# A change to a kernel

A Trainium2 kernel in raw Bass. Each change is traced through the code before it is run; then its result is given, and at the end why.

## The inputs

From the reference program:

~~~python
D_MODEL = 1024
BATCH = 1
SEQ = 256
DEPTH = 2
CONV_CH = D_MODEL // 2
CONV_WIDTH = 31
DIFF_QK_DIM = 64
DIFF_V_DIM = 2 * DIFF_QK_DIM
DIFF_HEADS = D_MODEL // 256
MOBA_HEAD_DIM = 64
MOBA_HEADS = D_MODEL // 128
MOBA_BLOCK = 256
MOBA_TOPK = 3
MOBA_Q_CHUNK = 32
ATTN_Q_BLOCK = 128
D_FF = 4 * D_MODEL
ROPE_THETA = 10000.0
N_BRANCHES = 3
LN_EPS = 1e-5
NEG = -1e30
DEEPNORM_ALPHA = (2.0 * DEPTH) ** 0.25
DEEPNORM_BETA = (8.0 * DEPTH) ** -0.25
COLS_CONV = 2 * CONV_CH
COLS_DIFF_QK = 2 * DIFF_HEADS * DIFF_QK_DIM
COLS_DIFF_V = DIFF_HEADS * DIFF_V_DIM
COLS_MOBA = MOBA_HEADS * MOBA_HEAD_DIM
COLS_GATE = N_BRANCHES * D_MODEL
IN_COLS = COLS_CONV + 2 * COLS_DIFF_QK + COLS_DIFF_V + 3 * COLS_MOBA + COLS_GATE
DEPTH_2 = 1
N_HEADS = 8
HEAD_DIM = 64
ATTN_WIDTH = N_HEADS * HEAD_DIM
KV_RANK = 128
IDX_HEADS = 8
IDX_DIM = 64
TOPK_MAX = 256
Q_BLOCK = 128
CHUNK = 128
GMLP_GROUPS = 4
GMLP_GROUP_DIM = 128
GMLP_WIDTH = GMLP_GROUPS * GMLP_GROUP_DIM
NUM_BUCKETS = 32
def setup_inputs(seed=0):
    out = dict(first_inputs(seed))
    for name, value in second_inputs(seed + 1).items():
        if name != "x":
            out[name + "_2"] = value
    return out
def setup_inputs(seed=0):
    import zlib
    import numpy as np
    out = dict(_drawn_inputs(seed))
    spreads = {}
    factors = {'b_gate': 5.037,
     'conv_b': 4.14,
     'conv_ln_g': 10.295,
     'conv_ln_b': 4.185,
     'lam_q1': 5.681,
     'lam_k1': 2.8,
     'lam_q2': 3.899,
     'lam_k2': 5.542,
     'diff_subln_g': 4.717,
     'b_ff1': 3.237,
     'kv_norm_g_2': 64.0,
     'ln_v_g_2': 162.52,
     'ln_v_b_2': 63.808,
     'b_spatial_2': 143.972,
     'norm1_g_2': 3.248,
     'norm2_g_2': 16.386,
     'router_group_b_2': 20.917,
     'router_expert_b_2': 50.815,
     'final_norm_g_2': 200.0,
     'rel_bias_2': 5.256}
    for name, (base, spread) in spreads.items():
        noise = np.random.default_rng([zlib.crc32(name.encode()), seed]).standard_normal(out[name].shape)
        drawn = base * np.exp(spread * noise) if base else spread * noise
        out[name] = __import__('jax').numpy.asarray(drawn.astype(out[name].dtype))
    for name, factor in factors.items():
        out[name] = (out[name] * factor).astype(out[name].dtype)
    return out
~~~

## The kernel

This version passes the check below. Parts that the changes do not touch are left out, as marked.

~~~python
import math
from contextlib import ExitStack
import numpy as np
import concourse.bass as bass
from concourse import mybir
F32, F32R, I32 = mybir.dt.float32, mybir.dt.float32r, mybir.dt.int32
ALU, ACT, AX = mybir.AluOpType, mybir.ActivationFunctionType, mybir.AxisListType
P = 128
T = 256
TT = T // P
D = 1024
KC = D // P
BANK = 512
NEG = -1e30
LAYERS = 2
CONV_CH, CONV_W = 512, 31
CC = CONV_CH // P
PAD = CONV_W - 1
# ... lines 19 to 33 left out
RAW, SPLIT = 4, 2
RAW_CREDIT, SPLIT_CREDIT = RAW, SPLIT
X_CREDIT = 3
UCOLS = 2048
# ... lines 38 to 40 left out
def unit_cols(u):
    return 12 * P if U_BR <= u < U_WO else UCOLS
N_HEADS, KV_RANK, TOPK, EPS = 8, 128, 64, 1e-6
N_EXPERTS = 32
# ... lines 45 to 48 left out
W_QI, W_K, W_Q, W_V, W_U, W_GA, W_GB, W_PB, W_PA, W_OUT, W_R = 0, 2, 3, 5, 7, 9, 13, 17, 19, 21, 25
K_COLS = KV_RANK + 64 + 8
LOADS = {W_K: 2, W_R: 2}
# ... lines 52 to 59 stand in the diff
    return 48 if U_BR <= u % UNITS < U_WO else 16
def raw_count(u):
    return sum(raw_inc(v) for v in range(u % RAW, u + 1, RAW))
RAW_INCS = [raw_count(UNITS - RAW + s) for s in range(RAW)]
PARAMS, CONSTS, BCASTS = 6 * 16, 4 * 16, 6 * 16
def bc(ap, axis, n):
    a = ap.unsqueeze(axis)
    shape = list(a.shape)
    shape[axis] = n
    return a.broadcast_to(shape)
def build(nc, t, out):
    ctx = ExitStack()
    with ctx:
        def sb(name, shape, dt=F32):
            return ctx.enter_context(nc.sbuf_tensor(name, shape, dt))
        def sem(name):
            return ctx.enter_context(nc.semaphore(name))
        raw = sb("raw", [P, RAW, UCOLS])
        with ExitStack() as dense:
            w_hi = dense.enter_context(nc.sbuf_tensor("w_hi", [P, SPLIT, UCOLS], F32R))
            w_lo = dense.enter_context(nc.sbuf_tensor("w_lo", [P, SPLIT, UCOLS], F32R))
        w_exp = sb("w_exp", [P, 2 * SPLIT, UCOLS])
        xT_hi = sb("xT_hi", [P, KC, T], F32R)
        xT_lo = sb("xT_lo", [P, KC, T], F32R)
        br_hi = sb("br_hi", [P, 3, CC, T], F32R)
        br_lo = sb("br_lo", [P, 3, CC, T], F32R)
        h_hi = br_hi[:, 0].rearrange("p (s c) t -> p s c t", s=2)
        h_lo = br_lo[:, 0].rearrange("p (s c) t -> p s c t", s=2)
# ... lines 88 to 104 stand in the diff
        rot = sb("rot", [P, 4, TT, HD])
        prm_all = sb("prm_all", [P, LAYERS, C_ALL])
        prm = sb("prm", [P, C_ALL])
# ... lines 108 to 112 left out
        row_cw = E[0:CONV_W * CC].rearrange("p s i t -> p (s i t)")[:, 0:LAYERS * P].rearrange("p (l c) -> p l c", l=LAYERS)
# ... lines 114 to 125 left out
        ps = ctx.enter_context(nc.psum_tensor("ps", [P, 8, BANK], F32))
        ACC, PT_B, O_B, TB, UB = 0, 2, 3, 4, 5
        ln_y = gT[:, 0:8, :].rearrange("p (a c) t -> p a (c t)", a=TT)
        ln_junk = gT[:, 8:16, :].rearrange("p (a c) t -> p a (c t)", a=TT)
        hn = gT[:, 16:24, :].rearrange("p (a c) t -> p a (c t)", a=TT)
        gel_s = gT[:, 16:18, :].rearrange("p c t -> p (c t)")
        gel_x = gT[:, 18:20, :].rearrange("p c t -> p (c t)")
        w_uk = gT[:, 20:22, :].rearrange("p c t -> p (c t)")
        w_uv = gT[:, 22:24, :].rearrange("p c t -> p (c t)")
        w_ukT = lnb[:, 0, 0:512].rearrange("p (c r) -> p c r", c=4)
        q2T, qiT = qkT[:, 0], qkT[:, 1]
# ... lines 137 to 143 stand in the diff
        ki2 = pT[:, 256:512].rearrange("p (a i d) -> p a i d", a=TT, i=2)
        o_lat = hflat[:, 768:1024].rearrange("p (i q) -> p i q", i=2)
# ... lines 146 to 166 stand in the diff
        slot_ids, slot_id, w_slot, most = rot_f[:, 0:CAP], rot_f[:, CAP:CAP + 1], rot_f[:, CAP + 2:CAP + 4], rot_f[:, CAP + 4:CAP + 5]
# ... lines 168 to 174 stand in the diff
        wi = sb("wi", [P, TT, 8])
        bsT = sb("bsT", [P, 4])
        rb = sb("rb", [P, 36])
        wdesc = sb("wdesc", [P, 8])
        rtT = lnb[0:36, 1, 0:T]
# ... lines 180 to 182 left out
        member, pos = rt[:, 5], rt[:, 4]
        rowsT = lamv[0:32].rearrange("p a d -> p (a d)").rearrange("p (k t) -> p k t", k=2)
        z_row = nc.dram_tensor("z_row", (N_HEADS, 512), F32, kind="Internal").ap()
        z_dram = nc.dram_tensor("z_dram", (N_HEADS, P, 512), F32, kind="Internal")
        rows_dram = nc.dram_tensor("rows_dram", (N_EXPERTS, 2, T), F32, kind="Internal").ap()
# ... lines 188 to 199 left out
        rt_copied, rt_mm, rt_log, rt_in, rt_exp, comb_ready, rowsT_c, rows_stored = [sem(x) for x in (
            "rt_copied", "rt_mm", "rt_log", "rt_in", "rt_exp", "comb_ready", "rowsT_c", "rows_stored")]
        RT_BACK, RT_POS, RT_ROWS = 1, 2, 3
        bias_in = [sem(f"bias_in{q}") for q in range(2)]
        rows_in = [sem(f"rows_in{q}") for q in range(2)]
        slots_in, pos_ready, more_ready, h2_hid, h2_lod = [sem(x) for x in (
            "slots_in", "pos_ready", "more_ready", "h2_hid", "h2_lod")]
        duo_in = [sem(f"duo_in{s}") for s in range(RING)]
        duo_used, picked, gathered, gath_c, put_ready = [sem(x) for x in (
            "duo_used", "picked", "gathered", "gath_c", "put_ready")]
        th_done, g_out, he_ready, heT_done, heT_c, y_done = [sem(x) for x in (
            "th_done", "g_out", "he_ready", "heT_done", "heT_c", "y_done")]
        y_hid, y_lod, scattered = [[sem(f"{x}{h}") for h in range(2)] for x in ("y_hid", "y_lod", "scattered")]
        summed, shifted = sem("summed"), sem("shifted")
# ... lines 214 to 249 left out
        score = ps[:, 0:2, 0:T]
        value = ps[:, O_B, 0:P]
        moba_o = rope[:, 0:2, T:T + P]
# ... lines 253 to 272 stand in the diff
            return [(kind, s) for kind, s in order if 0 <= s < 8]
        def latent_task(w, half):
            slot = 2 * (w - X_S) + half
            return slot if 0 <= slot < 8 else None
        def latent_pe(pe, kind, s):
            a, p = s // 4, s % 4
            if kind == "transpose":
# ... lines 280 to 322 left out
        def latent_dve(dve, kind, s):
            a, p = s // 4, s % 4
            if kind == "output":
                dve.wait_ge(a2_hi, s + 1)
                nc.vector.tensor_tensor(br_lo[:, 0, p, a * P:(a + 1) * P], ps[:, TB, 0:P], br_hi[:, 0, p, a * P:(a + 1) * P].bitcast(F32), ALU.subtract).then_inc(a2_lo, 1)
        @block.sync
        def _(sp):
# ... lines 330 to 334 left out
            for l in range(LAYERS):
                base = l * UNITS
                for u in range(U_BR):
                    if (l, u) == (0, RAW):
                        for dst, src in ((row_cw, t["conv_w"].rearrange("l k o (c p) -> (k o c) l p", p=P)),
# ... lines 340 to 344 left out
                            sp.dma_start(dst, src).then_inc(prm_in, 16)
                        for dst, src in ((rot[:], t["c_rot"].rearrange("k (a p) d -> p k a d", p=P)), (mask[:], t["c_mask"]), (t5, t["c_t5"]), (relb, t["rel_bias_2"])):
                            sp.dma_start(dst, src).then_inc(const_in, 16)
                    load(base, u, unit3(raw, u % RAW, KC, 256), w_in[:, bass.ds(l * KC, KC), COLS_OF[u] * 256:(COLS_OF[u] + 1) * 256])
                    if u == 12:
                        sp.wait_ge(x_out, l * 8 + X_CREDIT)
                        sp.wait_ge(z_row_in, 16)
                        for i, name in enumerate(("ln1_g", "ln1_b", "b_ff2")):
                            sp.dma_start(lnb[:, i, :], t[name][bass.ds(l, 1), :].rearrange("o d -> (o d)").partition_broadcast(P)).then_inc(lnb1_in, 16)
                for c in range(KC):
                    u = U_BR + c
                    sp.wait_ge(split_done, base + u + 1)
                    for b in range(3):
                        sp.dma_start(unit3(raw, u % RAW, 12, P)[:, b * CC:(b + 1) * CC, :],
                                     w_br[b][:, bass.ds(l * CC, CC), c * P:(c + 1) * P]).then_inc(raw_in[u % RAW], 16)
# ... lines 360 to 368 left out
                sp.wait_ge(x_out, l * 8 + 4 + X_CREDIT)
                for i, name in enumerate(("ln2_g", "ln2_b")):
                    sp.dma_start(lnb[:, i, :], t[name][bass.ds(l, 1), :].rearrange("o d -> (o d)").partition_broadcast(P)).then_inc(lnb2_in, 16)
                with sp.Fori(0, FFJ // 2 - 1) as i:
                    for q in range(2):
                        u = U_FF + 3 + 2 * q
                        j = i * 2 + (2 + q)
                        sp.wait_ge(split_done, base + i * 4 + (u + 1))
                        sp.dma_start(unit3(raw, u % RAW, KC, 256), w_f1[:, bass.ds(l * KC, KC), bass.ds(j * 256, 256)]).then_inc(raw_in[u % RAW], 16)
                        sp.wait_ge(split_done, base + i * 4 + (u + 2))
                        sp.dma_start(unit3(raw, (u + 1) % RAW, 2, D), w_f2[:, bass.ds(l * (D_FF // P) + i * 4 + 2 * (1 + q), 2), :]).then_inc(raw_in[(u + 1) % RAW], 16)
                ff2(UNITS - 1, FFJ - 1)
            w2 = t["w_in_2"].rearrange("o (k p) n -> p (o k) n", p=P)
            def load2(w, src, k, n, at=0, m=None):
                m = n if m is None else m
                if at == 0:
                    sp.wait_ge(split_done, G2 + w + 1)
                u = G2 + w
                sp.dma_start(unit3(raw, u % RAW, k, n)[:, :, at:at + m], src).then_inc(raw_in[u % RAW], 16)
# ... lines 388 to 392 left out
                for j in range(n):
                    load2(w0 + j, w2[:, :, o + 256 * j:o + 256 * (j + 1)], KC, 256)
            for w0, name in ((W_PB, "w_proj_b_2"), (W_PA, "w_proj_a_2")):
# ... lines 396 to 436 stand in the diff
                with sp.Fori(0, ROUNDS - 1) as r:
                    moe_loads(r)
            for a in range(TT):
                sp.wait_ge(normed, 2 * TT + a + 1)
                sp.dma_start(out.rearrange("o (a p) d -> p (o a) d", p=P)[:, a, :], x_nat[:, a, :]).then_inc(stored, 16)
            sp.wait_ge(stored, 16 * TT)
        @block.gpsimd
        def _(pool):
            nc.gpsimd.memset(hpad[:, :, 0:PAD], 0.0).then_inc(setup_p, 1)
# ... lines 446 to 454 left out
            pool.dma_start(z_dram.ap(), bc(z_row, 1, P)).then_inc(z_stored, 16)
            pool.wait_ge(x_out, LAYERS * 8 + X_CREDIT)
            pool.dma_start(lnb[:, 0, :], t["norm1_g_2"].rearrange("o d -> (o d)").partition_broadcast(P)).then_inc(late_in, 16)
# ... lines 458 to 470 left out
            def bias_load(s):
# ... lines 472 to 474 left out
                src = bass.AP(z_dram, 2 * p * P * 512 + 255 - a * P, [[511, P], [P * 512, 2], [1, P * (a + 1)]])
                pool.dma_start(bias_t[:, s % 2, :, 0:P * (a + 1)], src).then_inc(bias_in[s % 2], 16)
            bias_load(0)
            for s in range(8):
# ... lines 479 to 484 left out
                nc.gpsimd.tensor_tensor(b, b, bc(selm[:, s // 4, 0:nk], 1, 2), ALU.add).then_inc(bm_ready, 1)
            pool.wait_ge(ql_done, 4)
            pool.dma_start(lnb[:, 0, :], t["final_norm_g_2"].partition_broadcast(P)).then_inc(late_in, 16)
            pool.wait_ge(sp_out, TT)
            pool.dma_start(slot_ids, t["c_slots"].partition_broadcast(P)).then_inc(slots_in, 16)
            for i in range(2):
                pool.dma_start(slot_id[i * CAP:(i + 1) * CAP], t["c_slots"].rearrange("(s o) -> s o", o=1)).then_inc(slots_in, 16)
        @block.scalar
        def _(act):
# ... lines 494 to 505 left out
            for l in range(LAYERS):
# ... lines 507 to 528 left out
                for u in range(U_BR):
                    split_hi(u + 2)
                    bank = ps[:, UB + u % 3, :]
# ... lines 532 to 700 left out
            for w in range(W_PB):
# ... lines 702 to 706 left out
                bank = ps[:, UB + w % 3, :]
# ... lines 708 to 721 left out
                elif w < W_GA:
# ... lines 723 to 726 left out
                    nc.scalar.activation(gel_x, bank, ACT.Copy, scale=0.5).then_inc(ev2, 1)
                    act.wait_ge(gel_poly, n + 1)
                    nc.scalar.activation(gel_s, gel_s, ACT.Tanh, scale=2.0 * GELU_C).then_inc(gel_th, 1)
                else:
                    g = 2 * (w - W_GA)
                    nc.scalar.activation(gT[:, g:g + 2, :], two, ACT.Tanh, scale=0.5).then_inc(ev2, 1)
# ... lines 733 to 750 left out
            for w in range(W_PB, W_OUT):
                hi2(G2 + w + 2, W_COLS.get(w + 2, UCOLS))
                if w >= W_PA:
                    j = w - W_PA
                    act.wait_ge(proj_a, j + 1)
                    nc.scalar.activation(xT_hi[:, 4 * j:4 * j + 4, :], gT[:, 4 * j:4 * j + 4, :], ACT.Copy, scale=0.5).then_inc(pm_hi, 1)
# ... lines 757 to 770 left out
            act.wait_ge(rt_mm, RT_ROWS)
            nc.scalar.activation(rowsT[:, 0], ps[0:32, 6, 0:T], ACT.Copy)
            nc.scalar.activation(rowsT[:, 1], ps[0:32, 6, T:2 * T], ACT.Copy, scale=0.5).then_inc(rowsT_c, 1)
# ... lines 774 to 803 stand in the diff
                with act.Fori(0, ROUNDS - 1) as r:
                    moe_round(r)
            square_sums(x_nat, 2, (3, 3))
        @block.vector
        def _(dve):
# ... lines 809 to 823 left out
            def split(base, u, n=UCOLS, i=None):
                turn = (base + u) if i is None else (base + i + u)
                dve.wait_ge(hi_done, turn + 1)
                nc.vector.tensor_tensor(w_lo[:, u % SPLIT, 0:n], raw[:, u % RAW, 0:n], w_hi[:, u % SPLIT, 0:n].bitcast(F32), ALU.subtract).then_inc(split_done, 1)
            dve.sem_inc(split_done, RAW_CREDIT)
            split(0, 0)
            for l in range(LAYERS):
# ... lines 831 to 835 left out
                def make_xT(k):
                    for b in range(4):
                        dve.wait_ge(xT_hid, l * 8 + k * 4 + b + 1)
                        nc.vector.tensor_tensor(xT_lo[:, 2 * b:2 * b + 2, :], ps[:, ACC + b, :].rearrange("p (c t) -> p c t", c=2),
                                                xT_hi[:, 2 * b:2 * b + 2, :].bitcast(F32), ALU.subtract).then_inc(xT_lod, 1)
                def layer_norm(k, u):
# ... lines 842 to 848 left out
                    for a in range(TT):
# ... lines 850 to 856 left out
                        nc.vector.tensor_scalar(mv[:, a, 0:1], ln_sum[:, a, 0:1], ln_sum[:, a, 1:2], -1.0 / D, ALU.add, ALU.mult).then_inc(ln_mean, 1)
# ... lines 858 to 869 left out
                for u in range(U_BR):
# ... lines 871 to 910 left out
                    if u in U_QK:
# ... lines 912 to 924 left out
                        nc.vector.tensor_tensor(r2[:, :, :, half:HD], x[:, :, :, 0:half], bc(rot[:, q + 1, :, half:HD], 2, 4), ALU.mult).then_inc(rotated, 1)
                        dve.wait_ge(rotated, l * 8 + n + 1)
                        nc.vector.tensor_tensor(rope[:, n % 2, :], rope[:, n % 2, :], rope[:, 2, :], ALU.add).then_inc(roped, 1)
                    for n in range(conv_taps(u), conv_taps(u + 1)):
                        k, c = conv[n]
                        w = prm[:, C_CW + k * CC + c:C_CW + k * CC + c + 1]
                        if k == 0:
                            nc.vector.tensor_scalar(cv[:, c, :], hpad[:, c, 0:T], w, prm[:, C_CB + c:C_CB + c + 1], ALU.mult, ALU.add).then_inc(conv_link, 1)
                        else:
                            dve.wait_ge(conv_link, l * len(conv) + n - 1)
                            nc.vector.scalar_tensor_tensor(out=cv[:, c, :], in0=hpad[:, c, k:k + T], scalar=w, in1=cv[:, c, :], op0=ALU.mult, op1=ALU.add).then_inc(conv_link, 1)
                    if u == 21:
                        dve.wait_ge(csum_done, l * 2 + 1)
                        nc.vector.scalar_tensor_tensor(out=cv[:], in0=bc(ps[:, TB, T:2 * T], 1, CC), scalar=-1.0 / CONV_CH, in1=cv[:], op0=ALU.mult, op1=ALU.add).then_inc(c_dev, 1)
                    if u == 22:
# ... lines 940 to 946 stand in the diff
                        v, y, z = (rope[:, 0, 0:T], rope[:, 1, 0:T], rope[:, 2, 0:T])
                        link(nc.vector.tensor_scalar(v, ps[:, TB, T:2 * T], 1.0 / CONV_CH, LN_EPS, ALU.mult, ALU.add))
                        nc.vector.tensor_tensor(heads, heads, bc(gsub[:, l, :], 1, 8), ALU.mult).then_inc(o_normed, 1)
                        rsqrt_seed(v, y)
                        rsqrt_step(v, y, z)
                    if u == 24:
                        rsqrt_step(v, y, z)
                        rsqrt_step(v, y, z)
                        nc.vector.tensor_tensor(cv[:], cv[:], bc(y, 1, CC), ALU.mult).then_inc(c_norm, 1)
                    if u == 26:
                        dve.wait_ge(c_tanh, l + 1)
                        nc.vector.scalar_tensor_tensor(out=cv[:], in0=hpad[:, :, PAD:], scalar=1.0, in1=cv[:], op0=ALU.add, op1=ALU.mult).then_inc(c_silu, 1)
                    for s in (u - 14,) + ((TASKS - 2, TASKS - 1) if u == U_BR - 1 else ()):
                        if 8 <= s < TASKS:
                            a, h = s % 2, (s % 8) // 2
                            dve.wait_ge(pv_copied, l * TASKS + s + 1)
                            nc.vector.tensor_tensor(br_lo[:, 2, h, a * P:(a + 1) * P], moba_o[:, s % 2, :],
                                                    br_hi[:, 2, h, a * P:(a + 1) * P].bitcast(F32), ALU.subtract).then_inc(moba_lo, 1)
                    if 24 <= u < 28:
                        h = u - 24
                        dve.wait_ge(oT_hid, l * 4 + h + 1)
                        nc.vector.tensor_tensor(br_lo[:, 1, h, :], ps[:, TB, 0:T], br_hi[:, 1, h, :].bitcast(F32), ALU.subtract).then_inc(oT_lod, 1)
                    if u == 27:
                        dve.wait_ge(c_hi, l + 1)
                        nc.vector.tensor_tensor(br_lo[:, 0], cv[:], br_hi[:, 0].bitcast(F32), ALU.subtract).then_inc(c_lo, 1)
                def mixed_lo(c):
                    dve.wait_ge(m_hi, l * KC + c + 1)
                    nc.vector.scalar_tensor_tensor(out=xT_lo[:, c, :], in0=mix[:, c % 2, 0, :], scalar=0.5, in1=xT_hi[:, c, :].bitcast(F32), op0=ALU.mult, op1=ALU.subtract).then_inc(m_lo, 1)
# ... lines 975 to 998 left out
                def square(j, j0):
# ... lines 1000 to 1002 left out
                    nc.vector.tensor_tensor(ff_s[:, j0, :], ff_r[:, j0, :], ff_r[:, j0, :], ALU.mult).then_inc(ff_sq, 1)
# ... lines 1004 to 1218 left out
            nc.vector.tensor_tensor(ge, gl, over(col[0], 4), ALU.subtract).then_inc(rt_in, 1)
# ... lines 1220 to 1234 left out
            nc.vector.tensor_tensor(es, es, over(col[0], 8), ALU.subtract).then_inc(rt_in, 1)
# ... lines 1236 to 1259 left out
            for a in range(TT):
                last = nc.vector.tensor_tensor(comb[:, a].rearrange("p (g e) -> p g e", g=4), bc(oh[:, a], 2, 8), bc(o1[:, a], 1, 4), ALU.mult)
            last.then_inc(comb_ready, 1)
            dve.wait_ge(rt_mm, RT_POS)
            then(nc.vector.scalar_tensor_tensor(out=pos, in0=ps[:, 7, 0:64].rearrange("p (a e) -> p a e", a=TT), scalar=1e4, in1=member, op0=ALU.add, op1=ALU.mult))
            then(nc.vector.tensor_reduce(most, ps[:, 7, 64:96], AX.X, ALU.max))
            nc.vector.tensor_scalar(pos, pos, -1e4, None, ALU.add).then_inc(pos_ready, 1)
            nc.vector.tensor_scalar(more[:], most[0:1], float(CAP), None, ALU.is_gt).then_inc(more_ready, 1)
# ... lines 1268 to 1316 stand in the diff
                    moe_round(r)
            nc.vector.memset(nw[:, 2, 7:8], 0.0).then_inc(x_out, 1)
            rms_rows(2, x_nat, lnb[:, 0, :])
        @block.tensor
        def _(pe):
# ... lines 1322 to 1360 left out
            for l in range(LAYERS):
# ... lines 1362 to 1372 left out
                def scores(s):
# ... lines 1374 to 1376 left out
                    kind, c, a = 2 * (s // 8), (s % 8) // 2, s % 2
# ... lines 1378 to 1649 left out
            for k, x in enumerate((pos, comb)):
                for a in range(TT):
                    last = nc.tensor.transpose(ps[0:32, 6, k * T + a * P:k * T + (a + 1) * P], x[:, a, :], ident[:])
# ... lines 1653 to 1722 stand in the diff
            with pe.If(pe.value_load(more[0:1, 0:1]) > 0):
                with pe.Fori(0, ROUNDS - 1) as r:
                    moe_round(r)
_OUT = ((1, T, D), "float32")
def constants():
# ... lines 1728 to 1738 left out
    t5 = (np.arange(32)[:, None] == bucket[None, :]) & (n >= 0)[None, :]
# ... lines 1740 to 1757 left out
~~~

## The check

Each version is built for the chip and then run in the instruction-level simulator with its race detector on. The run must end, and the outputs must be finite and agree with the reference within bounds. A version can fail by a data race, a semaphore race, a deadlock, NaN or inf, wrong values, a read of memory that it has not written, or a refusal by the build. The simulator fills memory that was never written with NaN and refuses most reads of bytes that still belong to an earlier tile. The race detector takes semaphore waits and drains, with what follows from them, as order. Queue order serves between TensorE's matmuls and transposes, except in the row-tile case below; on another engine it does not order a compute instruction's write after an earlier compute instruction's read, whatever the distance. It also counts as data races, when nothing orders them, two engines on one PSUM bank and 32-partition quadrant, reads included; two matmuls from different row tiles of one tiling mode into one bank and quadrant; and two Pool instructions in which different Q7 cores both read or both write the same 16 partitions, the cores being counted from each operand's start partition. A wait on an engine's compute instruction covers its earlier compute instructions. Most reads of SBUF or PSUM bytes last written under another tensor's name are refused, padding included.

## Change 1, to the kernel above

~~~diff
--- before.py
+++ after.py
@@ -52,8 +52,10 @@
 W_COLS = {W_K: KC * K_COLS, W_R: KC * 36}
 CAP = 64
 PAIRS, ROUNDS = N_EXPERTS // 2, T // CAP
-DUOS, RING = 3 * PAIRS, 6
+QUADS = PAIRS // 2
+DUOS, RING, RING_R = 3 * PAIRS, 7, 6
 XG_B, GU_B, Y_BANKS = 4, 5, (6, 7)
+GATHER_BANKS = (4, 6, 7, 4)
 PROJ_BANKS = ((5, 6), (7, 4))
 X_IX, X_TOP, X_QL, X_LNV, X_SP, X_YB, X_S = 4, 6, 8, 8, 10, 11, 11
 def raw_inc(u):
@@ -88,17 +90,19 @@
         x_nat = sb("x_nat", [P, TT, D])
         lnb = sb("lnb", [P, 3, D])
         gT = sb("gT", [P, 24, T])
-        cv = sb("cv", [P, CC, T])
-        hpad = sb("hpad", [P, CC, PAD + T])
-        rope = sb("rope", [P, 3, 512])
+        cvh = sb("cvh", [P, CC * (PAD + 2 * T)])
+        cv = cvh[:, 0:CC * T].rearrange("p (c t) -> p c t", c=CC)
+        hpad = cvh[:, CC * T:].rearrange("p (c t) -> p c t", c=CC)
+        ro = sb("ro", [P, 5 * 512])
+        rope = ro[:, 0:3 * 512].rearrange("p (a b) -> p a b", a=3)
+        o_nat = ro[:, 3 * 512:].rearrange("p (s h d) -> p s h d", s=TT, h=4)
         E = sb("E", [P, 2, 2, T])
         pT = sb("pT", [P, 512])
-        o_nat = sb("o_nat", [P, TT, 4, P])
         qkT = sb("qkT", [P, 4, 4, T])
         vv = sb("vv", [P, 2, TT, 512])
-        mix = rope[:].rearrange("p a b -> p (a b)").rearrange("p (s b t) -> p s b t", s=2, b=3)
+        mix = ro[:, 0:3 * 512].rearrange("p (s b t) -> p s b t", s=2, b=3)
         ff_r = E[:].rearrange("p s i t -> p s (i t)")
-        ff_s = o_nat[:].rearrange("p s h d -> p s (h d)")
+        ff_s = ro[:, 3 * 512:].rearrange("p (s c) -> p s c", s=2)
         ident = sb("ident", [P, P])
         ones = sb("ones", [P, P])
         mask = sb("mask", [P, P])
@@ -137,7 +141,7 @@
         q_latT = qkT[:, 2:4].rearrange("p a c t -> p (a c) t")
         E2 = qkT[:, 0:2].rearrange("p a (b i) t -> p (a b) i t", i=2)
         ug, vg = vv[:, 0], vv[:, 1]
-        hflat = hpad[:].rearrange("p c t -> p (c t)")
+        hflat = cvh[:, CC * T:]
         ckv = hflat[:, 0:256].rearrange("p (a r) -> p a r", a=TT)
         ckvT = hflat[:, 256:512]
         kiT = hflat[:, 512:768]
@@ -146,21 +150,25 @@
         idx = rope[:, 0, :].rearrange("p (a k) -> p a k", a=TT)
         rel = rope[:, 1:3, :].rearrange("p s (i k) -> p s i k", i=2)
         selm = cv[:, 0:2, :]
-        bias_t = o_nat[:].rearrange("p s h d -> p s (h d)").rearrange("p s (i k) -> p s i k", i=2)
+        bias_t = ro[:, 3 * 512:].rearrange("p (s i k) -> p s i k", s=2, i=2)
         ws_nat = lamv[:].rearrange("p a d -> p (a d)").rearrange("p (g j) -> p g j", g=4)
         wsT = rot[:].rearrange("p k a d -> p (k a d)").rearrange("p (g i) -> p g i", g=4)
         kvg = gsub[:, 0, :]
         lnv_g, lnv_b = lnb[:, 2, 0:512], lnb[:, 2, 512:1024]
         h2_hi, h2_lo = [x[:, 0:2].rearrange("p a c t -> p a (c t)") for x in (br_hi, br_lo)]
-        xg = gT[:, 16:24, :].rearrange("p c t -> p (c t)").rearrange("p (q c s) -> p q c s", q=2, c=KC)
-        picks = xT_hi[:, 0:TT, :].rearrange("p a (q e s) -> p a q e s", q=2, e=2)
+        def xg_chunk(quad, k):
+            if quad % 2 == 0:
+                return gT[:, 16 + k, :]
+            return lnb[:, 1 + k // 4, (k % 4) * T:(k % 4 + 1) * T]
+        picks = xT_hi[:, 0:4, :].rearrange("p (a q) (e s) -> p a q e s", a=TT, e=4)
         place = [xT_lo[:, q, :].rearrange("p (a t) -> p a t", a=TT) for q in range(2)]
-        y_hi, y_lo = [[x[:, 2 + 2 * h:4 + 2 * h, :].rearrange("p c t -> p (c t)") for h in range(2)] for x in (xT_hi, xT_lo)]
+        y_hi, y_lo = [[x[:, 4 + 2 * h:6 + 2 * h, :].rearrange("p c t -> p (c t)") for h in range(2)] for x in (xT_hi, xT_lo)]
         heT = gT[:, 4, :].rearrange("p (c s) -> p c s", c=2)
         duos = [[qkT[:, 0:2].rearrange("p a c t -> p (a c t)"), qkT[:, 2:4].rearrange("p a c t -> p (a c t)")],
                 [vv[:].rearrange("p i a c -> p (i a c)"), gT[:, 8:16, :].rearrange("p c t -> p (c t)")],
                 [raw[:, 2, :], raw[:, 3, :]], [raw[:, 0, :], raw[:, 1, :]],
-                [w_exp[:, 0, :], w_exp[:, 1, :]], [w_exp[:, 2, :], w_exp[:, 3, :]]]
+                [w_exp[:, 0, :], w_exp[:, 1, :]], [w_exp[:, 2, :], w_exp[:, 3, :]],
+                [cvh[:, 0:UCOLS], ro[:, 0:UCOLS]]]
         slot_rows = E[:]
         eg, he = gT[:, 0:2, :], gT[:, 2:4, :]
         rot_f = rot[:].rearrange("p k a d -> p (k a d)")
@@ -168,7 +176,7 @@
         later = pT[:, 0:P]
         placed = pT[:].rearrange("p (q t) -> p q t", q=2)
         more = sb("more", [1, 1], I32)
-        t5 = o_nat[0:32].rearrange("p s h d -> p (s h d)")[:, 0:512]
+        t5 = ro[0:32, 3 * 512:4 * 512]
         relb = lnb[0:32, 2, 512:512 + N_HEADS]
         t5_row = lnb[0:N_HEADS, 2, 0:512]
         nm2, rs2 = sb("nm2", [P, 4, 2]), sb("rs2", [P, 4, 2])
@@ -253,20 +261,18 @@
         EV_A = U_BR - len(U_QK) + FFJ
         EV_D = len(U_QK) + KC
         EV_A_IN = U_BR - len(U_QK)
-        def moe_counts(r, i):
-            def plus(count, per_round, per_turn):
-                v = count if r is None else r * per_round + (count + per_round)
-                return v if i is None else i * per_turn + v
+        def moe_counts(r):
+            def plus(count, per_round):
+                return count if r is None else r * per_round + (count + per_round)
             return plus
-        def moe_steps(eng, step):
-            for p in range(3):
-                step(p)
-            with eng.Fori(0, (PAIRS - 4) // 2) as i:
-                for p in (3, 4):
-                    step(p, i)
-            step(PAIRS - 1)
-        def duo_arrived(eng, d, r, i):
-            eng.wait_ge(duo_in[d % RING], moe_counts(r, i)(32 * (d // RING + 1), 32 * DUOS // RING, 32))
+        def duo_slot(r, d):
+            return d % RING if r is None else d % RING_R
+        def duo_arrived(eng, r, d):
+            if r is None:
+                eng.wait_ge(duo_in[d % RING], 32 * (d // RING + 1))
+            else:
+                of_first = len([v for v in range(DUOS) if v % RING == d % RING_R])
+                eng.wait_ge(duo_in[d % RING_R], r * (32 * DUOS // RING_R) + 32 * (of_first + d // RING_R + 1))
         def latent_steps(w, half):
             slot = 2 * (w - X_S) + half
             order = [("transpose", slot - 2), ("values", slot - 3), ("output", slot - 4)]
@@ -396,41 +402,45 @@
                 for j in range(2):
                     load2(w0 + j, t[name].rearrange("o (k p) n -> p (o k) n", p=P)[:, :, 512 * j:512 * (j + 1)], CC, 512)
             e_in = [t[n].rearrange("o e (p k) n -> p (o e) (k n)", p=P) for n in ("w_gate_2", "w_up_2", "w_down_2")]
-            def load_duo(p, kind, i=None):
-                d = 3 * p + kind
+            def load_duo(d, r=None):
+                s = duo_slot(r, d)
                 for e in range(2):
-                    n = slice(2 * p + e, 2 * p + e + 1) if i is None else bass.ds(i * 4 + (2 * p + e), 1)
-                    sp.dma_start(duos[d % RING][e], e_in[kind][:, n, :].rearrange("p o n -> p (o n)")).then_inc(duo_in[d % RING], 16)
+                    n = 2 * (d // 3) + e
+                    sp.dma_start(duos[s][e], e_in[d % 3][:, n:n + 1, :].rearrange("p o n -> p (o n)")).then_inc(duo_in[s], 16)
             sp.wait_ge(t2_done, 8)
-            load_duo(0, 0)
+            load_duo(0)
             for k in range(4):
                 load2(W_OUT + k, t["w_out_2"].rearrange("o (k p) n -> p (o k) n", p=P)[:, 2 * k:2 * k + 2, :], 2, D)
             sp.wait_ge(ybT_done, 2)
             sp.wait_ge(proj_a, 2)
-            load_duo(0, 1)
+            load_duo(1)
             load2(W_R, t["router_group_w_2"].rearrange("o (k p) n -> p (o k) n", p=P), KC, 36, 0, 4)
             load2(W_R, t["router_expert_w_2"].rearrange("o (k p) n -> p (o k) n", p=P), KC, 36, 4, 32)
             sp.wait_ge(split_done, G2 + W_R - 2 + 1 + RAW_CREDIT)
-            load_duo(0, 2)
+            load_duo(2)
             sp.wait_ge(split_done, G2 + W_R + 1 + RAW_CREDIT)
-            load_duo(1, 0)
+            load_duo(3)
             sp.wait_ge(unit_done, G2 + W_R + 1 + SPLIT_CREDIT)
-            load_duo(1, 1)
-            load_duo(1, 2)
+            load_duo(4)
+            load_duo(5)
+            load_duo(6)
             sp.wait_ge(rows_stored, 16)
             def moe_loads(r):
-                def step(p, i=None):
+                plus = moe_counts(r)
+                for p in range(PAIRS):
                     if p >= 2 or r is not None:
-                        sp.wait_ge(put_ready, moe_counts(r, i)(p - 1, PAIRS, 2))
+                        sp.wait_ge(put_ready, plus(p - 1, PAIRS))
                     for e in range(2):
-                        src = rows_dram[2 * p + e:2 * p + e + 1] if i is None else rows_dram[bass.ds(i * 4 + (2 * p + e), 1)]
+                        src = rows_dram[2 * p + e:2 * p + e + 1]
                         sp.dma_start(slot_rows[e * CAP:(e + 1) * CAP, p % 2], src.rearrange("o k t -> (o k t)").partition_broadcast(CAP).rearrange("s (k t) -> s k t", k=2)).then_inc(rows_in[p % 2], 16)
-                    for kind in range(3):
-                        if r is None and p < 2:
-                            continue
-                        sp.wait_ge(duo_used, moe_counts(r, i)(3 * p + kind + 1 - RING, DUOS, RING))
-                        load_duo(p, kind, i)
-                moe_steps(sp, step)
+                    for d in range(3 * p, 3 * p + 3):
+                        if r is None:
+                            if d >= RING:
+                                sp.wait_ge(duo_used, d + 1 - RING)
+                                load_duo(d)
+                        else:
+                            sp.wait_ge(duo_used, plus(d + 1 - RING_R if d >= RING_R else 0, DUOS))
+                            load_duo(d, r)
             moe_loads(None)
             sp.wait_ge(more_ready, 1)
             with sp.If(sp.value_load(more[0:1, 0:1]) > 0):
@@ -774,30 +784,34 @@
             act.wait_ge(rowsT_c, 1)
             act.dma_start(rows_dram, rowsT).then_inc(rows_stored, 16)
             def moe_round(r):
-                def gather_copy(p, g, i=None):
-                    act.wait_ge(gathered, moe_counts(r, i)(2 * p + g + 1, 2 * PAIRS, 4))
-                    nc.scalar.activation(xg[:, p % 2, 4 * g:4 * g + 4], ps[:, XG_B, :].rearrange("p (c s) -> p c s", c=4), ACT.Copy).then_inc(gath_c, 1)
-                def step(p, i=None):
-                    plus, q = moe_counts(r, i), p % 2
-                    act.wait_ge(duo_used, plus(3 * p + 2, DUOS, RING))
+                plus = moe_counts(r)
+                def gather_copy(n):
+                    quad, j = n // 4, n % 4
+                    act.wait_ge(gathered, plus(n + 1, 4 * QUADS))
+                    bank = ps[:, GATHER_BANKS[j] if quad == 0 else XG_B, :].rearrange("p (c s) -> p c s", c=2)
+                    for c in range(2):
+                        last = nc.scalar.activation(xg_chunk(quad, 2 * j + c), bank[:, c, :], ACT.Copy)
+                    last.then_inc(gath_c, 1)
+                for n in range(4):
+                    gather_copy(n)
+                for p in range(PAIRS):
+                    q = p % 2
+                    act.wait_ge(duo_used, plus(3 * p + 2, DUOS))
                     nc.scalar.activation(eg[:, q, :], ps[:, GU_B, 0:T], ACT.Tanh, scale=0.5).then_inc(th_done, 1)
-                    if p < PAIRS - 1:
-                        gather_copy(p + 1, 0, i)
-                    act.wait_ge(heT_done, plus(p + 1, PAIRS, 2))
+                    if p // 2 < QUADS - 1:
+                        gather_copy(4 + 2 * p)
+                    act.wait_ge(heT_done, plus(p + 1, PAIRS))
                     nc.scalar.activation(heT, ps[:, GU_B, 0:2 * P].rearrange("p (c s) -> p c s", c=2), ACT.Copy).then_inc(heT_c, 1)
-                    if p < PAIRS - 1:
-                        gather_copy(p + 1, 1, i)
+                    if p // 2 < QUADS - 1:
+                        gather_copy(5 + 2 * p)
                     for h in range(2):
                         if h == 0:
-                            act.wait_ge(y_done, plus(p + 1, PAIRS, 2))
+                            act.wait_ge(y_done, plus(p + 1, PAIRS))
                         else:
-                            act.wait_ge(duo_used, plus(3 * p + 3, DUOS, RING))
+                            act.wait_ge(duo_used, plus(3 * p + 3, DUOS))
                         if p >= 1 or r is not None:
-                            act.wait_ge(scattered[h], plus(p, PAIRS, 2))
+                            act.wait_ge(scattered[h], plus(p, PAIRS))
                         nc.scalar.activation(y_hi[h], ps[:, Y_BANKS[h], :], ACT.Copy).then_inc(y_hid[h], 1)
-                for g in range(2):
-                    gather_copy(0, g)
-                moe_steps(act, step)
             moe_round(None)
             act.wait_ge(more_ready, 1)
             with act.If(act.value_load(more[0:1, 0:1]) > 0):
@@ -940,7 +954,7 @@
                         dve.wait_ge(pv_copied, l * TASKS + 8)
                         link(nc.vector.tensor_scalar(nw[:, 0, :], ss[:], 1.0 / P, LN_EPS, ALU.mult, ALU.add))
                         rsqrt(nw[:, 0, :], nw[:, 1, :], nw[:, 2, :])
-                        heads = o_nat[:].rearrange("p a h d -> p (a h) d")
+                        heads = ro[:, 3 * 512:].rearrange("p (h d) -> p h d", d=P)
                         link(nc.vector.tensor_tensor(heads, heads, bc(nw[:, 1, :], 2, P), ALU.mult))
                     if u == 23:
                         dve.wait_ge(csum_done, l * 2 + 2)
@@ -1268,49 +1282,46 @@
             dve.wait_ge(slots_in, 48)
             dve.wait_ge(pos_ready, 1)
             def moe_round(r):
-                def pick_tokens(p, i=None):
-                    plus = moe_counts(r, i)
+                plus = moe_counts(r)
+                def pick_tokens(quad):
+                    if quad >= 2:
+                        dve.wait_ge(gathered, plus(4 * quad - 4, 4 * QUADS))
+                    ids = slot_ids.unsqueeze(1).unsqueeze(1).broadcast_to([P, TT, 4, CAP])
+                    nc.vector.tensor_tensor(picks[:, :, quad % 2], ids, bc(pos[:, :, 4 * quad:4 * quad + 4], 3, CAP), ALU.is_equal).then_inc(picked, 1)
+                def place_slots(p):
+                    q = p % 2
+                    dve.wait_ge(rows_in[q], plus(32 * (p // 2 + 1), 16 * PAIRS))
                     if p >= 2:
-                        dve.wait_ge(gathered, plus(2 * p - 2, 2 * PAIRS, 4))
-                    at = pos[:, :, 2 * p:2 * p + 2] if i is None else pos[:, :, bass.ds(i * 4 + 2 * p, 2)]
-                    ids = slot_ids.unsqueeze(1).unsqueeze(1).broadcast_to([P, TT, 2, CAP])
-                    nc.vector.tensor_tensor(picks[:, :, p % 2], ids, bc(at, 3, CAP), ALU.is_equal).then_inc(picked, 1)
-                def place_slots(p, i=None):
-                    plus, q = moe_counts(r, i), p % 2
-                    dve.wait_ge(rows_in[q], plus(32 * (p // 2 + 1), 16 * PAIRS, 32))
-                    if p >= 2:
-                        dve.wait_ge(scattered[1], plus(p - 1, PAIRS, 2))
+                        dve.wait_ge(scattered[1], plus(p - 1, PAIRS))
                     nc.vector.tensor_scalar(place[q], slot_rows[:, q, 0, :].rearrange("p (a t) -> p a t", a=TT), slot_id, None, ALU.is_equal)
                     nc.vector.scalar_tensor_tensor(out=placed[:, q, :], in0=slot_rows[:, q, 0, :], scalar=slot_id, in1=slot_rows[:, q, 1, :], op0=ALU.is_equal, op1=ALU.mult, accum_out=w_slot[:, q:q + 1]).then_inc(put_ready, 1)
-                def step(p, i=None):
-                    plus, q = moe_counts(r, i), p % 2
-                    if 1 <= p < PAIRS - 1:
-                        pick_tokens(p + 1, i)
-                    place_slots(p, i)
-                    dve.wait_ge(th_done, plus(p + 1, PAIRS, 2))
-                    nc.vector.scalar_tensor_tensor(out=eg[:, q, :], in0=eg[:, q, :], scalar=1.0, in1=ps[:, GU_B, 0:T], op0=ALU.add, op1=ALU.mult).then_inc(g_out, 1)
-                    dve.wait_ge(put_ready, plus(p + 1, PAIRS, 2))
-                    dve.wait_ge(g_out, plus(p + 1, PAIRS, 2))
-                    nc.vector.scalar_tensor_tensor(out=he[:, q, :].rearrange("p (c n) -> p n c", c=2), in0=eg[:, q, :].rearrange("p (n c) -> p n c", c=2), scalar=w_slot[:, q:q + 1],
-                                                   in1=ps[:, GU_B, T:2 * T].rearrange("p (n c) -> p n c", c=2), op0=ALU.mult, op1=ALU.mult).then_inc(he_ready, 1)
-                    for h in range(2):
-                        dve.wait_ge(y_hid[h], plus(p + 1, PAIRS, 2))
-                        nc.vector.tensor_tensor(y_lo[h], ps[:, Y_BANKS[h], :], y_hi[h].bitcast(F32), ALU.subtract).then_inc(y_lod[h], 1)
                 if r is not None:
                     nc.vector.tensor_scalar(slot_ids, slot_ids, float(CAP), None, ALU.add).then_inc(shifted, 1)
                     nc.vector.tensor_scalar(slot_id, slot_id, float(CAP), None, ALU.add).then_inc(shifted, 1)
                     dve.wait_ge(shifted, r * 2 + 2)
                 pick_tokens(0)
                 pick_tokens(1)
-                moe_steps(dve, step)
-                plus = moe_counts(r, None)
+                for p in range(PAIRS):
+                    q = p % 2
+                    if q == 0 and 1 <= p // 2 < QUADS - 1:
+                        pick_tokens(p // 2 + 1)
+                    place_slots(p)
+                    dve.wait_ge(th_done, plus(p + 1, PAIRS))
+                    nc.vector.scalar_tensor_tensor(out=eg[:, q, :], in0=eg[:, q, :], scalar=1.0, in1=ps[:, GU_B, 0:T], op0=ALU.add, op1=ALU.mult).then_inc(g_out, 1)
+                    dve.wait_ge(put_ready, plus(p + 1, PAIRS))
+                    dve.wait_ge(g_out, plus(p + 1, PAIRS))
+                    nc.vector.scalar_tensor_tensor(out=he[:, q, :].rearrange("p (c n) -> p n c", c=2), in0=eg[:, q, :].rearrange("p (n c) -> p n c", c=2), scalar=w_slot[:, q:q + 1],
+                                                   in1=ps[:, GU_B, T:2 * T].rearrange("p (n c) -> p n c", c=2), op0=ALU.mult, op1=ALU.mult).then_inc(he_ready, 1)
+                    for h in range(2):
+                        dve.wait_ge(y_hid[h], plus(p + 1, PAIRS))
+                        nc.vector.tensor_tensor(y_lo[h], ps[:, Y_BANKS[h], :], y_hi[h].bitcast(F32), ALU.subtract).then_inc(y_lod[h], 1)
                 for h in range(2):
-                    dve.wait_ge(scattered[h], plus(PAIRS, PAIRS, 2))
+                    dve.wait_ge(scattered[h], plus(PAIRS, PAIRS))
                     for a in range(TT):
                         cols = slice(h * BANK, (h + 1) * BANK)
                         last = nc.vector.tensor_tensor(x_nat[:, a, cols], x_nat[:, a, cols], ps[:, ACC + 2 * a + h, :], ALU.add)
                 last.then_inc(summed, 1)
-                dve.wait_ge(summed, plus(1, 1, 0))
+                dve.wait_ge(summed, plus(1, 1))
             moe_round(None)
             with dve.If(dve.value_load(more[0:1, 0:1]) > 0):
                 with dve.Fori(0, ROUNDS - 1) as r:
@@ -1653,70 +1664,71 @@
             last.then_inc(rt_mm, 1)
             pe.wait_ge(h2_lod, 1)
             def moe_round(r):
-                def gather(p, g, i=None):
-                    plus, q = moe_counts(r, i), p % 2
-                    if g == 0:
-                        pe.wait_ge(picked, plus(p + 1, PAIRS, 2))
-                    if p or g:
-                        pe.wait_ge(gath_c, plus(2 * p + g, 2 * PAIRS, 4))
-                    for m in range(4):
-                        k = 4 * g + m
-                        for n, x in enumerate((h2_hi, h2_lo)):
+                plus = moe_counts(r)
+                def gather(n):
+                    quad, j = n // 4, n % 4
+                    if j == 0:
+                        pe.wait_ge(picked, plus(quad + 1, QUADS))
+                    if n == 3 or n >= 4:
+                        pe.wait_ge(gath_c, plus(n if n >= 4 else 1, 4 * QUADS))
+                    for c in range(2):
+                        k = 2 * j + c
+                        for i, x in enumerate((h2_hi, h2_lo)):
                             for a in range(TT):
-                                last = nc.tensor.matmul(ps[:, XG_B, m * P:(m + 1) * P], x[:, a, k * P:(k + 1) * P], picks[:, a, q], start=n == 0 and a == 0, stop=n == 1 and a == TT - 1)
+                                last = nc.tensor.matmul(ps[:, GATHER_BANKS[j] if quad == 0 else XG_B, c * T:(c + 1) * T], x[:, a, k * P:(k + 1) * P], picks[:, a, quad % 2],
+                                                        start=i == 0 and a == 0, stop=i == 1 and a == TT - 1)
                     last.then_inc(gathered, 1)
-                def inner(p, kind, i=None):
-                    plus, d = moe_counts(r, i), 3 * p + kind
-                    duo_arrived(pe, d, r, i)
+                def inner(p, kind):
+                    d = 3 * p + kind
+                    duo_arrived(pe, r, d)
                     if kind == 0 and (p or r is not None):
-                        pe.wait_ge(heT_c, plus(p, PAIRS, 2))
+                        pe.wait_ge(heT_c, plus(p, PAIRS))
                     for k in range(KC):
-                        if kind == 0 and k % 4 == 0:
-                            pe.wait_ge(gath_c, plus(2 * p + k // 4 + 1, 2 * PAIRS, 4))
+                        if kind == 0 and p % 2 == 0 and k % 2 == 0:
+                            pe.wait_ge(gath_c, plus(2 * p + k // 2 + 1, 4 * QUADS))
                         for e in range(2):
                             s = slice(e * CAP, (e + 1) * CAP)
-                            last = nc.tensor.matmul(ps[s, GU_B, kind * T:(kind + 1) * T], xg[:, p % 2, k, s], duos[d % RING][e][:, k * T:(k + 1) * T], start=k == 0, stop=k == KC - 1)
+                            x = xg_chunk(p // 2, k)[:, (2 * (p % 2) + e) * CAP:(2 * (p % 2) + e + 1) * CAP]
+                            last = nc.tensor.matmul(ps[s, GU_B, kind * T:(kind + 1) * T], x, duos[duo_slot(r, d)][e][:, k * T:(k + 1) * T], start=k == 0, stop=k == KC - 1)
                     last.then_inc(duo_used, 1)
-                def outer(p, i=None):
-                    plus, d = moe_counts(r, i), 3 * p + 2
-                    duo_arrived(pe, d, r, i)
-                    pe.wait_ge(heT_c, plus(p + 1, PAIRS, 2))
+                def outer(p):
+                    d = 3 * p + 2
+                    duo_arrived(pe, r, d)
+                    pe.wait_ge(heT_c, plus(p + 1, PAIRS))
                     for h in range(2):
                         if p or r is not None:
-                            pe.wait_ge(y_lod[h], plus(p, PAIRS, 2))
+                            pe.wait_ge(y_lod[h], plus(p, PAIRS))
                         for c in range(2):
                             for e in range(2):
                                 s = slice(e * CAP, (e + 1) * CAP)
-                                last = nc.tensor.matmul(ps[s, Y_BANKS[h], :], heT[:, c, s], duos[d % RING][e][:, c * D + h * BANK:c * D + (h + 1) * BANK], start=c == 0, stop=c == 1)
+                                last = nc.tensor.matmul(ps[s, Y_BANKS[h], :], heT[:, c, s], duos[duo_slot(r, d)][e][:, c * D + h * BANK:c * D + (h + 1) * BANK], start=c == 0, stop=c == 1)
                         last.then_inc(y_done if h == 0 else duo_used, 1)
-                def scatter(d, i=None):
+                def scatter(p):
                     for h in range(2):
-                        pe.wait_ge(y_lod[h], moe_counts(r, i)(d + 1, PAIRS, 2))
+                        pe.wait_ge(y_lod[h], plus(p + 1, PAIRS))
                         for a in range(TT):
                             for k, y in enumerate((y_lo[h], y_hi[h])):
-                                last = nc.tensor.matmul(ps[:, ACC + 2 * a + h, :], place[d % 2][:, a, :], y, start=d == 0 and k == 0, stop=d == PAIRS - 1 and k == 1)
+                                last = nc.tensor.matmul(ps[:, ACC + 2 * a + h, :], place[p % 2][:, a, :], y, start=p == 0 and k == 0, stop=p == PAIRS - 1 and k == 1)
                         last.then_inc(scattered[h], 1)
-                def step(p, i=None):
-                    plus, q = moe_counts(r, i), p % 2
-                    inner(p, 0, i)
-                    inner(p, 1, i)
-                    if p < PAIRS - 1:
-                        gather(p + 1, 0, i)
-                    if p >= 1:
-                        scatter(p - 1, i)
-                    pe.wait_ge(he_ready, plus(p + 1, PAIRS, 2))
-                    for c in range(2):
-                        last = nc.tensor.transpose(ps[:, GU_B, c * P:(c + 1) * P], he[:, q, c * P:(c + 1) * P], ident[:])
-                    last.then_inc(heT_done, 1)
-                    if p < PAIRS - 1:
-                        gather(p + 1, 1, i)
-                    outer(p, i)
                 if r is not None:
                     pe.wait_ge(summed, r + 1)
-                for g in range(2):
-                    gather(0, g)
+                for n in range(4):
+                    gather(n)
                 pe.wait_ge(rowsT_c, 1)
-                moe_steps(pe, step)
+                for p in range(PAIRS):
+                    inner(p, 0)
+                    inner(p, 1)
+                    if p // 2 < QUADS - 1:
+                        gather(4 + 2 * p)
+                    if p >= 1:
+                        scatter(p - 1)
+                    pe.wait_ge(he_ready, plus(p + 1, PAIRS))
+                    for c in range(2):
+                        last = nc.tensor.transpose(ps[:, GU_B, c * P:(c + 1) * P], he[:, p % 2, c * P:(c + 1) * P], ident[:])
+                    last.then_inc(heT_done, 1)
+                    if p // 2 < QUADS - 1:
+                        gather(5 + 2 * p)
+                    outer(p)
                 scatter(PAIRS - 1)
             moe_round(None)
             pe.wait_ge(more_ready, 1)
~~~

### Trace

1. The hunks in order.
   - Constants: adds `QUADS` = 8, `RING` 7, `RING_R` 6 and `GATHER_BANKS = (4, 6, 7, 4)`.
   - Buffers: `cv` and `hpad` become views of `cvh`; `rope`, `o_nat`, `mix` and `ff_s` become views of `ro`.
   - Views: `hflat`, `bias_t`, `t5` and `heads` follow; `xg` becomes `xg_chunk` over `gT` 16..23 or `lnb` rows 1 and 2; `picks` takes `xT_hi` chunks 0..3; `y_hi`/`y_lo` move to chunks 4..7; a seventh duo lies in `cvh` and `ro`.
   - Counts: `moe_counts` loses the inner-loop term; `duo_slot` is added and `duo_arrived` is rewritten.
   - SP: the loads are unrolled and duo 6 is preloaded.
   - ACT: four initial gather copies, then two per pair while `p // 2 < QUADS - 1`.
   - DVE: picks are made per quad.
   - PE: gathers are per quad with N = 256, and quad 0 goes to banks 4, 6, 7, 4.

2. Buffers. `cvh` holds 4·(30+512) = 2168 elements; the `hpad` part is 1144 = 4·286. `ro` holds 2560 = 1536 + 1024. The element totals equal those of the four old tensors, so there is no growth. `cvh[:, 0:UCOLS]` (2048 of 2168) and `ro[:, 0:UCOLS]` (2048 of 2560) are in bounds.

3. Does duo 6 overwrite live data? It covers `cv`, `ckv`, `ckvT`, `kiT`, `o_lat`, `idx`, `rel`, `selm` and `bias_t` slot 0. SP issues it after `sp.wait_ge(unit_done, G2 + W_R + 1 + SPLIT_CREDIT)`, when PE has finished the router unit, which comes after the latent tasks. The home of `rt` and the other router tiles is in left-out lines, so nothing is claimed about them. The printed users are all earlier.

4. Ring counts, first round. d = 7 goes to slot 0 and waits `duo_used` >= 1, so duo 0 is consumed. d = 24 goes to slot 3 and waits for 18, duo 17's count. d = 47 goes to slot 5 and waits for 41, duo 40's. Arrival is 32·(d // 7 + 1): duo 7 waits for 64 on slot 0.
   Later rounds: slot 0 held d = 0, 7, .., 42, seven in number; slots 1..5 likewise hold 7, since 47 % 7 = 5. For r = 0, d = 0 the wait is 32·(7 + 0 + 1) = 256, the eighth pair of transfers. Each further round adds 32·8. The load of d = 0 waits `plus(0, 48)` = 48, all of the first round. These agree.

5. Gather indices. In-loop gathers are n = 4+2p and 5+2p for p = 0..13, so n = 4..31, and with the first four that makes 32 = 4·`QUADS`. p = 0 makes n = 4, 5 and p = 1 makes 6, 7, which is quad 1. `inner(2, 0)` waits `gath_c` >= 5, 6, 7, 8: right. p = 13 makes n = 30, 31, before p = 14 needs quad 7 (waits 29..32). No count exceeds what is produced.

6. Could ACT and PE block each other? For p = 0 PE runs inner 0 and 1, then gather(4), which needs `gath_c` >= 4 from ACT's initial copies. ACT does its tanh on `duo_used` 2, then copy 4 on `gathered` 5. PE transposes after `he_ready`; ACT copies heT; gather(5) needs `gath_c` 5, already given. DVE's pick of quad 2 at p = 2 waits `gathered` >= 4, and gather(8) waits `picked` >= 3. There is no cycle.

7. Reuse of the xg halves. Copy 8 (quad 2) writes `gT` 16, 17 at p = 2, after ACT's `duo_used` >= 8. Quad 0 was read by the inners of p = 0 and 1, at most count 5. `lnb` rows 1 and 2 for quad 1 get their first write at n = 4, after `duo_used` 2; `rtT` was consumed by the routing that leads to `picked`. That is ordered. `lnb[:, 0]` holds the final norm gain and stays untouched.

8. Chunks of `xT_hi`: picks 0..3, y 4..7; `xT_lo`: place 0..1, y_lo 4..7. They are disjoint. Each gather matmul writes 256 fp32, two to a bank, with each start followed by its own accumulation to the end before the next start. The Trainium skill's PSUM page has a start clear the whole bank's bits, which harms only groups still open; the c = 0 group is closed when c = 1 starts.

9. The new banks 6 and 7 for gathers n = 1 and n = 2: who used them last? Bank 7: DVE reads `ps[:, 7, 0:64]` and `ps[:, 7, 64:96]`, then later raises `picked`, which gather(0) waits for. Ordered.
   Bank 6: PE transposes into `ps[0:32, 6, ...]` and raises `rt_mm`. ACT, on `act.wait_ge(rt_mm, RT_ROWS)`, reads `ps[0:32, 6, 0:T]` and `ps[0:32, 6, T:2 * T]` and raises `rowsT_c`. PE continues with `pe.wait_ge(h2_lod, 1)`, then `for n in range(4): gather(n)`, and only then `pe.wait_ge(rowsT_c, 1)`. Before the change only bank 4 was written ahead of that wait. Now gather(1) writes all of bank 6 on all partitions, ahead of it.

10. Does another wait cover ACT's read? gather(0) waits `picked` >= 1. The DVE lines from `pos_ready` to that pick wait only on `slots_in` and `pos_ready`; none follows `rowsT_c`. The rows transposes read `pos`, so ACT's read comes after the `pos_ready` work, and DVE's pick can run beside it.
   `slots_in` comes from the Pool queue, whose last wait is `sp_out`. `h2_lod` is raised in DVE code ahead of `slots_in`. It rests on ACT work that stands before the rowsT copies, since the ACT lines after them are printed and write no h2.
   gather(1) has no `gath_c` wait (`n == 3 or n >= 4`). gather(3) does wait for a copy queued behind the rowsT reads, but gather(1) precedes it. So nothing orders the ACT read of bank 6 before the PE write.

11. Consequence. PE's matmul and ACT's read meet in bank 6, quadrant 0, with no path between them. PE queue order does not reach ACT. The same PSUM page lists this pair as a collision, and the overwrite could also corrupt `rowsT`. The detector judges by order, so a lucky timing does not hide it.

12. Gathers 1 and 2 against the first use of the Y banks: `outer(0)` writes banks 6 and 7 after `heT_c` 1, which ACT raises behind its copies 0..3. Later rounds: gather(1) into bank 6 follows `summed`, after the y reads. Both are ordered.

13. Weighing. Counts, slots, chunks and the duo ring agree. The one fault is the write of bank 6 by gather(1) ahead of `pe.wait_ge(rowsT_c, 1)`, which is unordered on every schedule. The forecast is a data race reported at the start of the expert stage, before wrong values could be compared.

Verdict before the run: it fails with a data race (chance of passing: 5 in 100).

### Result

The version failed with a data race.

~~~text
PsumBankConflict: PSUM bank conflict (core 0): Activation READ(ps) and the earlier PE WRITE(ps) both use PSUM bank 6, partitions 0-31, and nothing orders them: the earlier instruction is PE instruction #7452 and engine Activation is only synchronized with PE instructions through #7436.
Prior Instruction I-12491 :  PE Matmult out=[dt.float32@ps_set+3328:[[4096, 128], [1, 256]]] in=[dt.float32r@xT_hi_set+512:[[2048, 128], [1, 256]], dt.float32r@br_lo_set+1408:[[3072, 128], [1, 128]]] start_tensor_calc=False stop_tensor_calc=True tile_size=(128, 128) tile_position=(0, 0)  update:S[gathered]++1
Current Instruction I-2446 : ACT Activation wait:S[rt_mm]>=3 out=[dt.float32@lamv_set:[[512, 32], [1, 256]]] in=[dt.float32@ps_set+3072:[[4096, 32], [1, 256]], 0, 1, 0] func=ActivationFunctionType.Copy 
~~~

## Trying a fix

Step 9 found it: the prior PE `Matmult` at `ps_set+3328` is `gather(1)`, columns 256 to 511 of bank 6; ACT's `rowsT` copy waits only `rt_mm` >= 3. PE must take `rowsT_c` ahead of the gathers, since bank 6's reader signals there.

~~~diff
--- before.py
+++ after.py
@@ -1713,7 +1713,7 @@
                 if r is not None:
                     pe.wait_ge(summed, r + 1)
+                pe.wait_ge(rowsT_c, 1)
                 for n in range(4):
                     gather(n)
-                pe.wait_ge(rowsT_c, 1)
                 for p in range(PAIRS):
                     inner(p, 0)
~~~

`rowsT_c` rises on the second ACT copy, and a wait on it covers the first, so both reads of bank 6 precede `gather(1)`. ACT needs only `rt_mm` for those copies, which PE raised earlier, so no cycle arises; in later rounds the wait is already met. No count or space changes. The remaining risk is a second fault behind this one, likeliest among left-out users of `cvh`, `ro` or bank 4; the printed counts agree. Chance of passing: 83 in 100.

The patched version passed the check.

The run confirms that with `pe.wait_ge(rowsT_c, 1)` ahead of all four gathers the detector finds no race and the outputs agree in the simulator; the patched version was not run on a chip. The patch cures the fault and keeps the whole change. It gives up the overlap of `gather(0)`, which writes bank 4, with the `rowsT` copies. A wait inside `gather` at n = 1 would also serve.

## Why change 1 failed

The rule is in the check's text and in the Trainium skill's PSUM page: two engines on one bank and quadrant, with nothing to order them, can collide, reads included, and the chip does not arbitrate. In the passing kernel the early gathers wrote bank 4, and the expert stage first wrote bank 6 after the `rowsT_c` wait. A chip could raise the collision error if the two overlap in time; if `gather(1)` writes first, as in the message, `rowsT` takes gathered values even without an overlap in time (not run).

The trace in hindsight. The forecast before the first run was right, and steps 9 and 10 decided it. The message confirms the bank, quadrant 0 and both engines.

Recounted and holding: 2168 and 2560 elements, arrival value 256 for the first later round, n = 4..31 in the loop, `gath_c` 5..8 for p = 2. Step 3 left the router tiles' home to left-out lines, and the pass of the patched version, which keeps the seventh duo, settles that doubt for the simulator. The same pass supports steps 6 and 7 on the gather order and the xg halves. Steps 7 and 10 lean partly on unprinted routing lines.

To carry over. When a change moves or spreads a matmul output to other PSUM banks, list for each new bank the last reads and writes by other engines in the quadrants it writes, and check that a wait which covers them, directly or through other waits, stands before the first write, not after it.
